# Level masks of the gated-linear-attention path: float32 in DRAM, staged through the arena and narrowed to uint8 on GpSimd

A Trainium2 kernel in raw Bass, reviewed for correctness before it was run.

## The reference

~~~python
import math
import jax, jax.numpy as jnp
from jax import lax
import numpy as np
D_MODEL = 2048
BATCH = 1
SEQ = 256
DEPTH = 1
D_MIX = D_MODEL
A_WIDTH = D_MIX // 2
A_HEADS = 8
A_HEAD_DIM = A_WIDTH // A_HEADS
IDX_HEADS = 16
IDX_DIM = 64
TOPK_MAX = 256
Q_BLOCK = 64
B_WIDTH = D_MIX - A_WIDTH
B_HEADS = 4
B_KEY_WIDTH = B_WIDTH // 2
B_DK = B_KEY_WIDTH // B_HEADS
B_DV = B_WIDTH // B_HEADS
GATE_RANK = 16
GATE_TEMP = 16.0
CHUNK = 64
NUM_BUCKETS = 32
MAX_DISTANCE = 128
EPS = 1e-6
IN_WIDTHS = (A_WIDTH, A_WIDTH, A_WIDTH, A_WIDTH,
             IDX_HEADS * IDX_DIM, IDX_DIM, IDX_HEADS,
             B_KEY_WIDTH, B_KEY_WIDTH, B_WIDTH, B_WIDTH,
             GATE_RANK)
IN_COLS = sum(IN_WIDTHS)
kernel_name = "hymba_dsa_gla_adaln_trunk"
def rmsnorm(x, g):
    x32 = x.astype(jnp.float32)
    r = x32 * lax.rsqrt(jnp.mean(x32 * x32, axis=-1, keepdims=True) + EPS)
    return (r * g.astype(jnp.float32)).astype(x.dtype)
def t5_bucket(dist):
    max_exact = NUM_BUCKETS // 2
    d = jnp.maximum(dist, 0)
    df = jnp.maximum(d, 1).astype(jnp.float32)
    large = max_exact + (jnp.log(df / max_exact) / math.log(MAX_DISTANCE / max_exact)
                         * (NUM_BUCKETS - max_exact)).astype(jnp.int32)
    large = jnp.minimum(large, NUM_BUCKETS - 1)
    return jnp.where(d < max_exact, d, large)
def dsa_attention(q, k, v, iq, ik, iw, rel_bias):
    bsz, T, H, dh = q.shape
    topk = min(TOPK_MAX, T // 4)
    nb = T // Q_BLOCK
    def blockify(a):
        return jnp.moveaxis(a.reshape((bsz, nb, Q_BLOCK) + a.shape[2:]), 1, 0)
    key_pos = jnp.arange(T, dtype=jnp.int32)
    ik32 = ik.astype(jnp.float32)
    iw32 = iw.astype(jnp.float32) * (IDX_HEADS ** -0.5 * IDX_DIM ** -0.5)
    gather = jax.vmap(lambda kb, ib: kb[ib])
    def one_block(args):
        qb, iqb, iwb, start = args
        qpos = start + jnp.arange(Q_BLOCK, dtype=jnp.int32)
        s = jnp.einsum('bqjd,bsd->bqsj', iqb.astype(jnp.float32), ik32)
        score = jnp.einsum('bqsj,bqj->bqs', jax.nn.relu(s), iwb)
        causal = key_pos[None, :] <= qpos[:, None]
        score = jnp.where(causal[None], score, -jnp.inf)
        _, idx = lax.top_k(score, topk)
        valid = idx <= qpos[None, :, None]
        ks = gather(k, idx)
        vs = gather(v, idx)
        logits = jnp.einsum('bqhd,bqkhd->bhqk', qb, ks,
                            preferred_element_type=jnp.float32) * (dh ** -0.5)
        bucket = t5_bucket(qpos[None, :, None] - idx)
        logits = logits + jnp.moveaxis(rel_bias.astype(jnp.float32)[bucket], -1, 1)
        logits = jnp.where(valid[:, None], logits, -jnp.inf)
        p = jax.nn.softmax(logits, axis=-1)
        return jnp.einsum('bhqk,bqkhd->bqhd', p.astype(v.dtype), vs)
    starts = jnp.arange(nb, dtype=jnp.int32) * Q_BLOCK
    out = lax.map(one_block, (blockify(q), blockify(iq), blockify(iw32), starts))
    return jnp.moveaxis(out, 0, 1).reshape(bsz, T, H, dh)
def gla_chunked(q, k, v, log_a):
    bsz, T, H, dk = q.shape
    dv = v.shape[-1]
    nc = T // CHUNK
    f32 = jnp.float32
    def chunks(a):
        return jnp.moveaxis(a.astype(f32).reshape((bsz, nc, CHUNK) + a.shape[2:]), 1, 0)
    tri = jnp.tril(jnp.ones((CHUNK, CHUNK), dtype=bool))[None, :, :, None, None]
    def step(S, inp):
        qc, kc, vc, gc = inp
        b = jnp.cumsum(gc, axis=1)
        b_last = b[:, -1]
        o_inter = jnp.einsum('bthk,bhkv->bthv', qc * jnp.exp(b), S)
        diff = b[:, :, None] - b[:, None, :]
        decay = jnp.exp(jnp.where(tri, diff, -jnp.inf))
        attn = jnp.einsum('bthk,bshk,btshk->bhts', qc, kc, decay)
        o_intra = jnp.einsum('bhts,bshv->bthv', attn, vc)
        k_dec = kc * jnp.exp(b_last[:, None] - b)
        S_new = jnp.exp(b_last)[..., None] * S + jnp.einsum('bshk,bshv->bhkv', k_dec, vc)
        return S_new, o_inter + o_intra
    S0 = jnp.zeros((bsz, H, dk, dv), f32)
    _, o = lax.scan(step, S0, (chunks(q), chunks(k), chunks(v), chunks(log_a)))
    return jnp.moveaxis(o, 0, 1).reshape(bsz, T, H, dv).astype(v.dtype)
def hybrid_layer(x, shift, scale, gate, norm_g, w_in, w_alpha_up, b_alpha, gla_g,
                 w_out, rel_bias):
    bsz, T, _ = x.shape
    h = rmsnorm(x, norm_g) * (1.0 + scale[:, None]) + shift[:, None]
    proj = jnp.einsum('btd,dc->btc', h, w_in)
    points = np.cumsum(IN_WIDTHS)[:-1].tolist()
    aq, ak, av, ag, iq, ik, iw, bq, bk, bv, bg, ba = jnp.split(proj, points, axis=-1)
    heads_a = lambda a: a.reshape(bsz, T, A_HEADS, A_HEAD_DIM)
    a_out = dsa_attention(heads_a(aq), heads_a(ak), heads_a(av),
                          iq.reshape(bsz, T, IDX_HEADS, IDX_DIM), ik, iw, rel_bias)
    a_out = a_out.reshape(bsz, T, A_WIDTH) * jax.nn.silu(ag)
    pre = jnp.einsum('btr,rk->btk', ba, w_alpha_up) + b_alpha
    log_a = jax.nn.log_sigmoid(pre.astype(jnp.float32)) / GATE_TEMP
    heads_k = lambda a: a.reshape(bsz, T, B_HEADS, B_DK)
    b_out = gla_chunked(heads_k(bq) * (B_DK ** -0.5), heads_k(bk),
                        bv.reshape(bsz, T, B_HEADS, B_DV), heads_k(log_a))
    b_out = rmsnorm(b_out, gla_g).reshape(bsz, T, B_WIDTH) * jax.nn.silu(bg)
    y = jnp.einsum('btc,cd->btd', jnp.concatenate([a_out, b_out], axis=-1), w_out)
    return x + gate[:, None] * y
def setup_inputs(seed: int = 0) -> dict:
    key = jax.random.key(seed)
    ks = jax.random.split(key, 12)
    f32 = jnp.float32
    nrm = lambda k, shape, s: jax.random.normal(k, shape, f32) * s
    return {
        "x": nrm(ks[0], (BATCH, SEQ, D_MODEL), 1.0),
        "c": nrm(ks[1], (BATCH, D_MODEL), 1.0),
        "w_ada": nrm(ks[2], (DEPTH, D_MODEL, 3 * D_MODEL), 0.5 * D_MODEL ** -0.5),
        "b_ada": nrm(ks[3], (DEPTH, 3 * D_MODEL), 0.02),
        "norm_g": 1.0 + nrm(ks[4], (DEPTH, D_MODEL), 0.02),
        "w_in": nrm(ks[5], (DEPTH, D_MODEL, IN_COLS), D_MODEL ** -0.5),
        "w_alpha_up": nrm(ks[6], (DEPTH, GATE_RANK, B_KEY_WIDTH), GATE_RANK ** -0.5),
        "b_alpha": nrm(ks[7], (DEPTH, B_KEY_WIDTH), 0.02),
        "gla_g": 1.0 + nrm(ks[8], (DEPTH, B_DV), 0.02),
        "w_out": nrm(ks[9], (DEPTH, D_MIX, D_MODEL), D_MIX ** -0.5),
        "rel_bias": nrm(ks[10], (NUM_BUCKETS, A_HEADS), 0.5),
        "final_g": 1.0 + nrm(ks[11], (D_MODEL,), 0.02),
    }
def reference(x, c, w_ada, b_ada, norm_g, w_in, w_alpha_up, b_alpha, gla_g, w_out,
              rel_bias, final_g):
    c_act = jax.nn.silu(c)
    for l in range(DEPTH):
        mod = jnp.einsum('bd,de->be', c_act, w_ada[l]) + b_ada[l]
        shift, scale, gate = jnp.split(mod, 3, axis=-1)
        x = hybrid_layer(x, shift, scale, gate, norm_g[l], w_in[l], w_alpha_up[l],
                         b_alpha[l], gla_g[l], w_out[l], rel_bias)
    return rmsnorm(x, final_g)
_drawn_inputs = setup_inputs
def setup_inputs(seed=0):
    import zlib
    import numpy as np
    out = dict(_drawn_inputs(seed))
    spreads = {}
    factors = {'b_ada': 3.811,
     'norm_g': 7.565,
     'b_alpha': 30.617,
     'gla_g': 33.376,
     'rel_bias': 3.618,
     'final_g': 8.644}
    for name, (base, spread) in spreads.items():
        noise = np.random.default_rng([zlib.crc32(name.encode()), seed]).standard_normal(out[name].shape)
        drawn = base * np.exp(spread * noise) if base else spread * noise
        out[name] = __import__('jax').numpy.asarray(drawn.astype(out[name].dtype))
    for name, factor in factors.items():
        out[name] = (out[name] * factor).astype(out[name].dtype)
    return out
~~~

## The kernel before

This version passed the check below.

Parts that the change does not touch are left out, as marked.

~~~python
from contextlib import ExitStack
import numpy as np
import concourse.bass as bass
from concourse import mybir
ALU = mybir.AluOpType
ACT = mybir.ActivationFunctionType
AX_X = mybir.AxisListType.X
F32 = mybir.dt.float32
F32R = mybir.dt.float32r
U8 = mybir.dt.uint8
P = 128
EPS = 1e-6
TOPK_MAX = 256
BUCKETS, MAX_DISTANCE = 32, 128
GATE_TEMP = 16.0
BLK = 512
CHUNK_KT = 2
RAW, SPLIT = 8, 4
ADA_SLOTS, ADA_KT, ADA_COLS = 5, 8, 256
SIDE_BANK = 4
CAUSAL_FILL = -3.0e38
TAKEN = -3.4e38
TAKEN_BELOW = -3.35e38
UNSELECTED = -1.0e30
def t5_bucket(dist):
    exact = BUCKETS // 2
    d = np.maximum(dist, 0)
    large = exact + (np.log(np.maximum(d, 1).astype(np.float32) / np.float32(exact))
                     / np.log(MAX_DISTANCE / exact) * (BUCKETS - exact)).astype(np.int32)
    return np.where(d < exact, d, np.minimum(large, BUCKETS - 1))
def constants(T):
    i = np.arange(P)
    ident = np.eye(P, dtype=np.float32)
    fill = np.where(i[None, :] > i[:, None], CAUSAL_FILL, 0.0).astype(np.float32)
    square = np.concatenate([ident, ident[::-1], fill], axis=1)
    dist = T - 1 - np.arange(T + P)
    onehot = (t5_bucket(dist)[None, :] == np.arange(BUCKETS)[:, None]).astype(np.float32)
    s, t = i[:, None], i[None, :]
    masks = [s == t] + [(s // (2 * m) == t // (2 * m)) & (s % (2 * m) < m) & (t % (2 * m) >= m)
                        for m in LEVELS]
    return square, onehot, np.stack(masks, 1).astype(np.uint8)
LEVELS = (64, 32, 16, 8, 4, 2, 1)
def build(nc, x, c, w_ada, b_ada, norm_g, w_in, w_alpha_up, b_alpha, gla_g, w_out, rel_bias,
          final_g, square, onehot, masks, band_scratch, out):
    T, D = x.shape
    KT = D // P
    NKP = KT // CHUNK_KT
    TT = T // P
    HA, DA = rel_bias.shape[1], P
    A_W = HA * DA
    RANK, B_KW = w_alpha_up.shape
    HB, DK = B_KW // P, P
    DV = gla_g.shape[0]
    B_W = HB * DV
    IH, ID = 16, 64
    TOPK = min(TOPK_MAX, T // 4)
    assert (T, D, DK * HB, TT) == (256, 2048, 512, 2) and A_W == B_W == 1024
    AQ, AK, AV, AG = (n * A_W for n in range(4))
    IQ = 4 * A_W
    IK = IQ + IH * ID
    BQ = IK + ID + IH
    BK = BQ + B_KW
    BV = BK + B_KW
    BG = BV + B_W
    BA = BG + B_W
    NAR = ID + IH + RANK
    EARLY = (IQ, IQ + BLK, BK)
    BLOCKS = (BQ, BV, BV + BLK, AQ, AQ + BLK, AK, AK + BLK, AV, AV + BLK, AG, AG + BLK,
              BG, BG + BLK)
    B_BQ, B_BV, B_AQ, B_AK, B_AV, B_AG, B_BG = 0, 1, 3, 5, 7, 9, 11
    NIN, NOUT = len(BLOCKS), D // BLK
    E0 = len(EARLY) * NKP
    CHUNKS = E0 + (NIN + NOUT) * NKP
    HALF = NKP // 2
    STEPS = 2 * (NIN + NOUT)
    def names(stem, n):
        return [f"{stem}{i}" for i in range(n)]
    PLAN = {
        0: [(n, "A") for n in names("T_iq0_", 2) + ["T_nar"]],
# ... lines 80 to 103 left out
    GATE_SUMS = {21: [0], 22: [1], 23: [2], 24: [3], 25: [4], 26: [5], 27: [6], 28: [7, 8], 29: [9, 10],
                 30: [11, 12], 31: [13, 14], 32: [15]}
    sum_step = {n: s for s, ns in GATE_SUMS.items() for n in ns}
    GATE_LOADS = {}
    for n, s in sum_step.items():
        GATE_LOADS.setdefault(max(s - 1, sum_step[n - 3] + 1 if n >= 3 else 0), []).append(n)
    GATE_STEPS = {23: 0, 25: 1, 27: 2, 29: 3, 30: 4, 31: 5, 32: 6, 33: 7}
    for s, j in GATE_STEPS.items():
        PLAN.setdefault(s, []).append((f"gate{j}", "V"))
    USES = [u for s in sorted(PLAN) for u in PLAN[s]]
    ORDER = {name: i for i, (name, _) in enumerate(USES)}
    DRAINER = dict(USES)
    def drained_count(name):
        return sum(1 for n, d in USES[:ORDER[name] + 1] if d == DRAINER[name])
    with ExitStack() as ctx:
        def sb(name, shape, dt=F32):
            return ctx.enter_context(nc.sbuf_tensor(name, shape, dt))
        def sem(name):
            return ctx.enter_context(nc.semaphore(name))
# ... lines 123 to 134 left out
        ident, flip, fill = sq[:, 0:P], sq[:, P:2 * P], sq[:, 2 * P:3 * P]
        lvl_mask = sb("lvl_mask", [P, 1 + len(LEVELS), P], U8)
        NROWS = 3 * KT + HB
        small = sb("small", [P, 344])
        at = [0]
        def tiny(n):
            at[0] += n
            assert at[0] <= 344
            return small[:, at[0] - n:at[0]]
        c_raw, c_act = tiny(KT), tiny(KT)
        cols = tiny(NROWS)
        mod = tiny(4)
        half = tiny(1)
        stats = tiny(8)
        iws = tiny(TT * IH)
        top8 = tiny(TT * 8)
        lmax, nmax, rsum, rinv = tiny(16), tiny(16), tiny(16), tiny(16)
        gss, gms, grs = tiny(8), tiny(8), tiny(8)
        zss, zsum, zrs = tiny(8), tiny(2), tiny(2)
        gla_gb = sb("gla_gb", [P, DV])
        KW = 256
        arena = sb("arena", [P, 72 * KW])
        def place(kib, words):
            o = int(kib * KW)
            return arena[:, o:o + words]
        ada = [place(8 * i, ADA_KT * ADA_COLS).rearrange("p (k n) -> p k n", k=ADA_KT) for i in range(ADA_SLOTS)]
        xT = place(40, KT * T).rearrange("p (k t) -> p k t", k=KT)
        acc = [place(56 + i, ADA_COLS) for i in range(4)]
        nar_raw = place(60, KT * NAR).rearrange("p (k n) -> p k n", k=KT)
        x_nat = raw[:, 4:8, :, :].rearrange("p a k n -> p (a k n)").rearrange("p (t d) -> p t d", t=TT)
        x_junk = place(40, D)
        rows = place(67, P)
        onehot_sb = place(68.25, T + P)
        relb = place(69.75, HA)
        stage = [place(4 * i, TT * BLK).rearrange("p (t n) -> p t n", t=TT) for i in range(3)]
        relu = [place(8 + 1.5 * i, 3 * P) for i in range(2)]
        iqT = place(12, 8 * T).rearrange("p (c t) -> p c t", c=8)
        bkT, bqT = place(20, HB * T), place(24, HB * T)
        cum = place(28, HB * T)
        expo = [place(32, HB * T), place(36, HB * T)]
        qk = [place(40, HB * T), place(44, HB * T)]
        attn = place(48, 3 * BLK).rearrange("p (b n) -> p b n", b=3)
        bv = place(54, TT * B_W).rearrange("p (t n) -> p t n", t=TT)
        score = place(62, 3 * P)
        select = place(63.5, 3 * P)
        nst = place(65, TT * 160).rearrange("p (t n) -> p t n", t=TT)
        ikT = place(66.25, T)
        baT = place(67.25, T)
        band_sb = place(70, T + P)
        qT = place(12, HA * T).rearrange("p (h t) -> p h t", h=HA)
        kT = place(20, HA * T).rearrange("p (h t) -> p h t", h=HA)
        o_b = place(28, TT * B_W).rearrange("p (t n) -> p t n", t=TT)
        prob = place(36, HA * 3 * P).rearrange("p (h n) -> p h n", h=HA)
        v_a = place(54, TT * A_W).rearrange("p (t n) -> p t n", t=TT)
        probT = place(0, HA * 3 * P).rearrange("p (h n) -> p h n", h=HA)
        silu_a = place(12, TT * A_W).rearrange("p (t n) -> p t n", t=TT)
        mix_a = place(20, TT * A_W).rearrange("p (t n) -> p t n", t=TT)
        silu_b = [place(4 * i, TT * BLK).rearrange("p (t n) -> p t n", t=TT) for i in range(2)]
        gate_slot = [place(36 + 8 * i, ADA_KT * ADA_COLS).rearrange("p (k n) -> p k n", k=ADA_KT) for i in range(2)]
        gate_slot.append(hankel[:, :, :].rearrange("p h t -> p (h t)").rearrange("p (k n) -> p k n", k=ADA_KT))
        gate_acc = [place(62 + i, ADA_COLS) for i in range(8)]
# ... lines 196 to 198 left out
        w_alpha = sb("w_alpha", [RANK, B_KW])
        ones = sb("ones", [P, P])
        bank = [ctx.enter_context(nc.psum_tensor(f"bank{i}", [P, BLK], F32)) for i in range(8)]
        ADA_BANK, NAR_BANK = 7, 6
        def side(name):
            return bank[SIDE_BANK + ORDER[name] % 4]
        x_in, c_in, rows_in, square_in, tables_in, nar_in = (
            sem(n) for n in ("x_in", "c_in", "rows_in", "square_in", "tables_in", "nar_in"))
        raw_in = [sem(f"raw_in{i}") for i in range(RAW)]
        ada_in = [sem(f"ada_in{i}") for i in range(ADA_SLOTS)]
        gate_in = [sem(f"gate_in{i}") for i in range(3)]
        band_out, hankel_in, x_again, fin_in, gate_bias_in = (
            sem(n) for n in ("band_out", "hankel_in", "x_again", "fin_in", "gate_bias_in"))
        out_done = sem("out_done")
        hi_made, lo_made, chunk_used = sem("hi_made"), sem("lo_made"), sem("chunk_used")
        nar_hi_made, nar_lo_made, nar_done = sem("nar_hi_made"), sem("nar_lo_made"), sem("nar_done")
        early_drained, block_drained = sem("early_drained"), sem("block_drained")
        x_squared, x_rstd, x_normed, xT_filled, xT_drained = (
            sem(n) for n in ("x_squared", "x_rstd", "x_normed", "xT_filled", "xT_drained"))
        c_acted, cols_filled, cols_made = sem("c_acted"), sem("cols_filled"), sem("cols_made")
        scale_used, shift_used, scale_summed = sem("scale_used"), sem("shift_used"), sem("scale_summed")
        mod_filled, mod_read = sem("mod_filled"), sem("mod_read")
        h_made, h_hi_made, h_lo_made = sem("h_made"), sem("h_hi_made"), sem("h_lo_made")
        side_filled, drained_act, drained_dve = sem("side_filled"), sem("drained_act"), sem("drained_dve")
        iws_made, pre_made, cum_made = sem("iws_made"), sem("pre_made"), sem("cum_made")
        ones_made = sem("ones_made")
        expo_made, decay_made, level_made = sem("expo_made"), sem("decay_made"), sem("level_made")
        relu_used, select_made = sem("relu_used"), sem("select_made")
        gss_made, grs_made, o_b_made = sem("gss_made"), sem("grs_made"), sem("o_b_made")
        nmax_made, prob_made, rinv_made = sem("nmax_made"), sem("prob_made"), sem("rinv_made")
        silu_a_made, mix_a_made, silu_b_made, mix_b_made = (
            sem(n) for n in ("silu_a_made", "mix_a_made", "silu_b_made", "mix_b_made"))
        mixT_hi_made = sem("mixT_hi_made")
        gate_used, gate_summed = sem("gate_used"), sem("gate_summed")
        z_made, z_squared, zsum_made, z_rstd, z_scaled = (
            sem(n) for n in ("z_made", "z_squared", "zsum_made", "z_rstd", "z_scaled"))
        act_step, dve_step, pool_step = sem("act_step"), sem("dve_step"), sem("pool_step")
        def wait_drained(eng, name):
            eng.wait_ge(drained_act if DRAINER[name] == "A" else drained_dve, drained_count(name))
        def wait_filled(eng, name):
            eng.wait_ge(side_filled, ORDER[name] + 1)
        def chunk_source(g):
            if g < E0:
                kp, c0 = g // len(EARLY), EARLY[g % len(EARLY)]
            else:
                blk, kp = divmod(g - E0, NKP)
                c0 = BLOCKS[blk] if blk < NIN else (blk - NIN) * BLK
            w = w_in if g < E0 + NIN * NKP else w_out
            r0 = kp * CHUNK_KT * P
            return w[r0:r0 + CHUNK_KT * P, c0:c0 + BLK].rearrange("(k p) n -> p k n", p=P)
        def ada_source(col0, half_):
            v = w_ada.rearrange("(p k) n -> p k n", k=KT)
            return v[:, half_ * ADA_KT:(half_ + 1) * ADA_KT, col0:col0 + ADA_COLS]
        block = ctx.enter_context(nc.Block())
        @block.sync
        def _(sp):
            sp.dma_start(x_nat, x.rearrange("(t p) d -> p t d", p=P)).then_inc(x_in, 16)
            sp.dma_start(c_raw, c.rearrange("(p k) -> p k", k=KT)).then_inc(c_in, 16)
            sp.dma_start(sq[:, :], square).then_inc(square_in, 16)
            sp.dma_start(rows[0:KT, :], norm_g.rearrange("(k p) -> k p", p=P)).then_inc(rows_in, 16)
            sp.dma_start(rows[KT:3 * KT, :], b_ada[0:2 * D].rearrange("(k p) -> k p", p=P)).then_inc(rows_in, 16)
            sp.dma_start(rows[3 * KT:NROWS, :], b_alpha.rearrange("(k p) -> k p", p=P)).then_inc(rows_in, 16)
            def load_raw(g):
                if g >= RAW:
                    sp.wait_ge(lo_made, g - RAW + 1)
                elif g >= 4:
                    sp.wait_ge(xT_filled, 8)
                sp.dma_start(raw[:, g % RAW, :, :], chunk_source(g)).then_inc(raw_in[g % RAW], 16)
            def load_ada(n):
                kp, r = divmod(n, 4)
                if n >= ADA_SLOTS:
                    pk, pr = divmod(n - ADA_SLOTS, 4)
                    if pr < 2:
                        sp.wait_ge(scale_used, 2 * pk + pr + 1)
                    else:
                        sp.wait_ge(shift_used, 2 * pk + pr - 1)
                col0 = (D if r < 2 else 0) + kp * ADA_COLS
                sp.dma_start(ada[n % ADA_SLOTS], ada_source(col0, r % 2)).then_inc(ada_in[n % ADA_SLOTS], 16)
            for kp in range(NKP):
                for r in range(4):
                    load_ada(4 * kp + r)
                for j in range(len(EARLY)):
                    load_raw(len(EARLY) * kp + j)
                if kp == 0:
                    narrow = ((0, IK, ID + IH), (ID + IH, BA, RANK))
                    for o, c0, n in narrow:
                        sp.dma_start(nar_raw[:, :, o:o + n],
                                     w_in[:, c0:c0 + n].rearrange("(k p) n -> p k n", p=P)).then_inc(nar_in, 16)
                    sp.dma_start(lvl_mask[:, :, :], masks).then_inc(tables_in, 16)
                    sp.dma_start(w_alpha[:, :], w_alpha_up).then_inc(tables_in, 16)
                    sp.dma_start(gla_gb[:, :], gla_g.partition_broadcast(P)).then_inc(tables_in, 16)
                    sp.dma_start(onehot_sb[0:BUCKETS, :], onehot).then_inc(tables_in, 16)
                    sp.dma_start(relb[0:BUCKETS, :], rel_bias).then_inc(tables_in, 16)
                    sp.dma_start(gate_b[:, :], b_ada[2 * D:3 * D].partition_broadcast(P)).then_inc(gate_bias_in, 16)
            for s in range(STEPS):
                for i in range(HALF):
                    load_raw(E0 + HALF * s + i)
            for i in range(2 * TT):
                t, hf = divmod(i, 2)
                sp.wait_ge(z_scaled, i + 1)
                sp.dma_start(out[t * P:(t + 1) * P, hf * D // 2:(hf + 1) * D // 2],
                             z[:, t, hf * D // 2:(hf + 1) * D // 2]).then_inc(out_done, 16)
            sp.wait_ge(out_done, 16 * 2 * TT)
        @block.gpsimd
        def _(pool):
            pool.memset(ones[:, :], 1.0).then_inc(ones_made, 1)
            pool.memset(half, -0.5).then_inc(pool_step, 1)
            pool.wait_ge(pool_step, 1)
            steps = [1]
            def link(ins):
                steps[0] += 1
                ins.then_inc(pool_step, 1)
                pool.wait_ge(pool_step, steps[0])
            def rsqrt_mean(out_, sums, mean, n, done):
                link(pool.tensor_scalar(mean, sums, 1.0 / n, EPS, ALU.mult, ALU.add))
                w = sums.shape[1]
                pool.tensor_tensor(out_, mean, half.to_broadcast([P, w]), ALU.pow).then_inc(done, 1)
            pool.wait_ge(x_squared, TT)
            rsqrt_mean(stats[:, 4:6], stats[:, 0:2], stats[:, 2:4], D, x_rstd)
            pool.wait_ge(cum_made, 1)
            cv = cum.rearrange("p (h t u) -> p h t u", h=HB, t=TT)
            ev = expo[0].rearrange("p (h t u) -> p h t u", h=HB, t=TT)
            pool.tensor_copy(ev[:, :, 1, :], cv[:, :, 1, :])
            pool.tensor_tensor(ev[:, :, 0, :], cv[:, :, 0, P - 1:P].to_broadcast([P, HB, P]), cv[:, :, 0, :],
                               ALU.subtract).then_inc(expo_made, 1)
            for i, m in enumerate(LEVELS):
                if i >= 1:
                    pool.wait_ge(level_made, i)
                n = HB * T // (2 * m)
                lv = cum.rearrange("p (n two m) -> p n two m", two=2, m=m)
                le = expo[(i + 1) % 2].rearrange("p (n two m) -> p n two m", two=2, m=m)
                last = lv[:, :, 0, m - 1:m].to_broadcast([P, n, m])
                pool.tensor_tensor(le[:, :, 1, :], lv[:, :, 1, :], last, ALU.subtract)
                pool.tensor_tensor(le[:, :, 0, :], last, lv[:, :, 0, :], ALU.subtract).then_inc(expo_made, 1)
            pool.wait_ge(gss_made, TT * HB)
            rsqrt_mean(grs, gss, gms, DV, grs_made)
            pool.wait_ge(zsum_made, 1)
            rsqrt_mean(zrs, zsum, stats[:, 6:8], D, z_rstd)
        @block.scalar
        def _(act):
            steps = [0]
            def link(ins):
                steps[0] += 1
                ins.then_inc(act_step, 1)
                act.wait_ge(act_step, steps[0])
# ... lines 344 to 375 left out
            for kp in range(NKP):
                act.wait_ge(h_made, kp + 1)
                k0 = kp * CHUNK_KT
                act.activation(h_hi[:, k0:k0 + CHUNK_KT, :], xT[:, k0:k0 + CHUNK_KT, :], ACT.Copy).then_inc(h_hi_made, 1)
                for j in range(len(EARLY)):
                    make_hi(len(EARLY) * kp + j)
            for i in range(HALF):
                make_hi(E0 + i)
# ... lines 384 to 414 left out
                    wait_filled(act, f"{stem}{i}")
                    act.activation(hi_dst[:, 2 * i:2 * i + 2, :].rearrange("p c t -> p (c t)"), side(f"{stem}{i}")[:, :],
                                   ACT.Copy).then_inc(mixT_hi_made, 1)
            def z_squares(blk):
                for t in range(TT):
                    act.wait_ge(z_made, 2 * blk + t + 1)
                    ins = act.activation(junk, z[:, t, blk * BLK:(blk + 1) * BLK], ACT.Square,
                                         accum_out=zss[:, 4 * t + blk:4 * t + blk + 1])
                    ins.then_inc(z_squared, 1)
                    act.wait_ge(z_squared, 2 * blk + t + 1)
            for s in range(STEPS):
                if s == 27:
                    act.wait_ge(chunk_used, E0 + NIN * NKP)
                    mixT_hi("mixB", h_hi[:, KT // 2:KT, :], 0)
                if s > 0:
                    for i in range(HALF):
                        make_hi(E0 + HALF * s + i)
                for n in GATE_LOADS.get(s, ()):
                    if n == 0:
                        wait_filled(act, "pt7")
                    if n >= 3:
                        act.wait_ge(gate_used, n - 2)
                    act.dma_start(gate_slot[n % 3], ada_source(2 * D + n // 2 * ADA_COLS, n % 2)
                                  ).then_inc(gate_in[n % 3], 16)
                if s == 1:
                    drain_turned("T_iq0_", iqT, 0)
                    wait_filled(act, "T_nar")
                    act.activation(ikT, side("T_nar")[:, 0:T], ACT.Copy)
                    act.activation(baT[0:RANK, :], side("T_nar")[0:RANK, T:2 * T], ACT.Copy).then_inc(drained_act, 1)
                if s == 2:
                    drain_turned("T_iq1_", iqT, 4)
                    drain_turned("T_bk_", bkT.rearrange("p (c t) -> p c t", c=HB), 0)
                    drain_block(B_BQ, lambda t: stage[0][:, t, :])
                if s == 3:
                    for i in range(2):
                        wait_filled(act, f"pre{i}")
                        for j in range(2):
                            hd = 2 * i + j
                            ins = act.activation(cum[:, hd * T:(hd + 1) * T], side(f"pre{i}")[:, j * T:(j + 1) * T],
                                                 ACT.Identity, bias=cols[:, 3 * KT + hd:3 * KT + hd + 1])
                        ins.then_inc(drained_act, 1)
                    wait_drained(act, "pre1")
                    link(act.activation(expo[0], cum, ACT.Abs))
                    link(act.activation(expo[0], expo[0], ACT.Exp, scale=-1.0))
                    act.activation(expo[0], expo[0], ACT.Ln, bias=1.0).then_inc(pre_made, 1)
                    wait_filled(act, "band")
                    act.activation(band_sb[0:HA, :], side("band")[0:HA, 0:T + P], ACT.Copy).then_inc(drained_act, 1)
                    wait_drained(act, "band")
                    act.dma_start(band_scratch, band_sb[0:HA, :]).then_inc(band_out, 16)
                if s == 4:
                    drain_turned("T_bq_", bqT.rearrange("p (c t) -> p c t", c=HB), 0, scale=DK ** -0.5)
# ... lines 466 to 543 left out
        def _(dve):
            steps = [0]
            def mark(ins):
                steps[0] += 1
                ins.then_inc(dve_step, 1)
                return steps[0]
            def link(ins):
                dve.wait_ge(dve_step, mark(ins))
# ... lines 552 to 583 left out
            for kp in range(NKP):
# ... lines 585 to 593 left out
                    dve.wait_ge(nar_hi_made, 1)
                    dve.tensor_tensor(nar_lo, nar_raw, nar_hi, ALU.subtract).then_inc(nar_lo_made, 1)
                    dve.wait_ge(xT_drained, 8)
                dve.wait_ge(mod_filled, kp + 1)
                pm = bank[ADA_BANK][:, 4 * kp:4 * kp + 4].rearrange("p (a k) -> p a k", a=2)
                bias = cols[:, KT:3 * KT].rearrange("p (a k) -> p a k", a=2)[:, :, 2 * kp:2 * kp + 2]
                dve.tensor_tensor(mod.rearrange("p (a k) -> p a k", a=2), pm, bias, ALU.add).then_inc(mod_read, 1)
                dve.wait_ge(mod_read, kp + 1)
                link(dve.tensor_tensor(mod[:, 0:2], mod[:, 0:2], cols[:, 2 * kp:2 * kp + 2], ALU.mult))
                k0 = kp * CHUNK_KT
                for i in range(CHUNK_KT):
                    ins = dve.tensor_scalar(xT[:, k0 + i, :], xT[:, k0 + i, :], mod[:, i:i + 1], mod[:, 2 + i:3 + i],
                                            ALU.mult, ALU.add)
                ins.then_inc(h_made, 1)
                dve.wait_ge(h_made, kp + 1)
                dve.wait_ge(h_hi_made, kp + 1)
                dve.tensor_tensor(h_lo[:, k0:k0 + CHUNK_KT, :], xT[:, k0:k0 + CHUNK_KT, :],
                                  h_hi[:, k0:k0 + CHUNK_KT, :], ALU.subtract).then_inc(h_lo_made, 1)
                for j in range(len(EARLY)):
                    make_lo(len(EARLY) * kp + j)
            iws_v = iws.rearrange("p (t j) -> p t j", t=TT)
            parts = ((0, 0, P), (1, P, 3 * P))
            def start_scores():
                dve.wait_ge(early_drained, 5)
                dve.wait_ge(square_in, 16)
                dve.wait_ge(tables_in, 16 * 5)
                dve.tensor_scalar(iws_v, nst[:, :, 2 * ID:2 * ID + IH], IH ** -0.5 * ID ** -0.5, None, ALU.mult
                                  ).then_inc(iws_made, 1)
                dve.memset(score[:, P:2 * P], 0.0)
                dve.tensor_copy(score[:, 0:P], fill)
                link(dve.tensor_copy(score[:, 2 * P:3 * P], fill))
                dve.wait_ge(iws_made, 1)
            def add_heads(lo, hi):
                for j in range(lo, hi):
                    wait_drained(dve, f"idx{j}")
                    if j > 0:
                        dve.wait_ge(relu_used, j)
                    for t, c0, c1 in parts:
                        ins = dve.scalar_tensor_tensor(out=score[:, c0:c1], in0=relu[j % 2][:, c0:c1],
                                                       scalar=iws_v[:, t, j:j + 1], in1=score[:, c0:c1],
                                                       op0=ALU.mult, op1=ALU.add)
                    ins.then_inc(relu_used, 1)
            def topk_rounds(n):
                for _ in range(n):
                    for t, c0, c1 in parts:
                        m1 = mark(dve.max(top8[:, 8 * t:8 * t + 8], score[:, c0:c1]))
                    dve.wait_ge(dve_step, m1)
                    for t, c0, c1 in parts:
                        m2 = mark(dve.match_replace(score[:, c0:c1], top8[:, 8 * t:8 * t + 8], score[:, c0:c1], TAKEN))
                    dve.wait_ge(dve_step, m2)
            def make_select():
# ... lines 645 to 657 left out
            def level(i):
                m = P if i == 0 else LEVELS[i - 1]
                dve.wait_ge(decay_made, i + 1)
                if i >= 2:
                    wait_filled(dve, "cross" if i == 2 else f"L{LEVELS[i - 3]}_1")
                if i == 0:
                    wait_drained(dve, "T_bq_1")
# ... lines 665 to 668 left out
            def take_level(name, t, lvl):
                wait_filled(dve, name)
                hv = lambda a: a.rearrange("p (h t) -> p h t", h=HB)
                dve.copy_predicated(hv(attn[:, t, :]), lvl_mask[:, lvl, :].unsqueeze(1).to_broadcast([P, HB, P]),
                                    hv(side(name)[:, :])).then_inc(drained_dve, 1)
                wait_drained(dve, name)
# ... lines 675 to 732 left out
                        mk = mark(dve.tensor_tensor(tmp, bank[b][:, :], gate_b[:, cs], ALU.mult))
                    else:
                        dve.tensor_tensor(tmp, bank[b][:, :], gate_b[:, cs], ALU.mult)
                dve.wait_ge(dve_step, mk)
                for t in range(TT):
                    dve.tensor_tensor(z[:, t, cs], z[:, t, cs], silu_b[0][:, t, :], ALU.add).then_inc(z_made, 1)
                dve.wait_ge(z_made, 2 * blk + 2)
            for s in range(STEPS):
                if s == 27:
                    mixT_lo("mixB", h_hi[:, KT // 2:KT, :], h_lo[:, KT // 2:KT, :], 4)
                for i in range(HALF):
                    make_lo(E0 + HALF * s + i)
                if s == 1:
                    start_scores()
                if s == 4:
                    cumulate()
                    add_heads(0, 2)
                if s == 5:
                    add_heads(2, 6)
                if s == 6:
                    add_heads(6, 10)
                if s == 7:
                    level(0)
                    add_heads(10, 14)
                if s == 8:
                    take_level("diag0", 0, 0)
                    take_level("diag1", 1, 0)
                    level(1)
                    add_heads(14, 16)
                    dve.wait_ge(relu_used, IH)
                if s == 9:
                    wait_filled(dve, "cross")
                    dve.tensor_copy(attn[:, 2, :], side("cross")[:, :]).then_inc(drained_dve, 1)
                    take_level("L64_0", 0, 1)
                    take_level("L64_1", 1, 1)
                    level(2)
                    topk_rounds(1)
                if s == 10:
                    take_level("L32_0", 0, 2)
                    take_level("L32_1", 1, 2)
                    level(3)
                    level(4)
                    topk_rounds(1)
                if s == 11:
                    for m in (16, 8):
                        for t in range(TT):
                            take_level(f"L{m}_{t}", t, 1 + LEVELS.index(m))
                    level(5)
                    topk_rounds(1)
                if s == 12:
                    take_level("L4_0", 0, 5)
# ... lines 784 to 787 left out
                if s == 13:
                    for m in (2, 1):
                        for t in range(TT):
                            take_level(f"L{m}_{t}", t, 1 + LEVELS.index(m))
                    topk_rounds(1)
                if s in (14, 15, 16):
# ... lines 794 to 842 left out
        def _(pe):
            def three(out_, hi, lo, whi, wlo, first, last):
                pe.matmul(out_, hi, whi, start=first, stop=False, skip_group_check=True)
                pe.matmul(out_, hi, wlo, start=False, stop=False, skip_group_check=True)
                return pe.matmul(out_, lo, whi, start=False, stop=last, skip_group_check=True)
            def use_chunk(g, kp, banks, s_hi, s_lo):
                pe.wait_ge(lo_made, g + 1)
# ... lines 850 to 856 left out
            def fill_side(name):
                if ORDER[name] >= 4:
                    wait_drained(pe, USES[ORDER[name] - 4][0])
                return side(name)
            def turn(stem, st, idn=ident):
                for i in range(2):
# ... lines 863 to 882 left out
            for kp in range(NKP):
# ... lines 884 to 897 left out
                pe.wait_ge(scale_used, 2 * kp + 2)
                pe.wait_ge(ones_made, 1)
                for ct in range(2):
                    for i in range(2):
# ... lines 902 to 904 left out
                pe.wait_ge(h_lo_made, kp + 1)
                for j in range(len(EARLY)):
                    use_chunk(len(EARLY) * kp + j, kp, 2 * j, lambda k: h_hi[:, k, :], lambda k: h_lo[:, k, :])
                if kp == 0:
                    pe.wait_ge(nar_lo_made, 1)
# ... lines 910 to 930 left out
            def level_products(i):
                pe.wait_ge(level_made, i + 1)
                for t in range(TT):
                    tile = lambda hd: qkv[i % 2][:, hd, t * P:(t + 1) * P]
                    pair_products(f"L{LEVELS[i - 1]}_{t}", tile, tile)
            def turn_mix(stem, src):
                for i in range(4):
# ... lines 938 to 943 left out
            for s in range(STEPS):
# ... lines 945 to 955 left out
                if s == 26:
                    wait_drained(pe, "mixA3")
                if s == 27:
                    wait_drained(pe, "mixB3")
                if blk < NIN:
                    s_hi, s_lo = (lambda k: h_hi[:, k, :]), (lambda k: h_lo[:, k, :])
                else:
                    s_hi = lambda k: a_hi[:, k, :] if k < KT // 2 else h_hi[:, k, :]
                    s_lo = lambda k: a_lo[:, k, :] if k < KT // 2 else h_lo[:, k, :]
                for i in range(HALF):
                    use_chunk(E0 + s * HALF + i, second * HALF + i, 2 * (blk % 2), s_hi, s_lo)
                if s == 0:
                    pe.wait_ge(early_drained, 7)
                    pe.wait_ge(mod_read, NKP)
                    turn("T_iq0_", stage[0])
                    b = fill_side("T_nar")
                    for t in range(TT):
                        pe.transpose(b[:, t * P:(t + 1) * P], nst[:, t, 0:2 * ID], ident)
                        ins = pe.transpose(b[0:RANK, T + t * P:T + (t + 1) * P], nst[:, t, 2 * ID + IH:160], ident)
                    ins.then_inc(side_filled, 1)
                if s == 1:
                    turn("T_iq1_", stage[1])
                    turn("T_bk_", stage[2])
                if s == 2:
                    wait_drained(pe, "T_nar")
                    pe.wait_ge(tables_in, 16 * 5)
                    for i in range(2):
                        b = fill_side(f"pre{i}")
                        for j in range(2):
                            hd = 2 * i + j
                            ins = pe.matmul(b[:, j * T:(j + 1) * T], w_alpha[:, hd * DK:(hd + 1) * DK], baT[0:RANK, :],
                                            start=True, stop=True)
                        ins.then_inc(side_filled, 1)
                    b = fill_side("band")
                    pe.matmul(b[0:HA, 0:T + P], relb[0:BUCKETS, :], onehot_sb[0:BUCKETS, :], start=True, stop=True
                              ).then_inc(side_filled, 1)
                if s == 3:
                    pe.wait_ge(block_drained, B_BQ + 1)
                    turn("T_bq_", stage[0])
                    wait_drained(pe, "T_iq1_1")
                    index_heads(0, 2)
                if s in (4, 5, 6):
                    index_heads(4 * s - 14, 4 * s - 10)
                if s == 7:
                    index_heads(14, 16)
                    for t in range(TT):
                        pair_products(f"diag{t}", lambda hd: bkv[:, hd, t * P:(t + 1) * P],
                                      lambda hd: bqv[:, hd, t * P:(t + 1) * P])
                if s == 8:
                    pe.wait_ge(level_made, 1)
                    pair_products("cross", lambda hd: qkv[0][:, hd, 0:P], lambda hd: qkv[0][:, hd, P:T])
# ... lines 1007 to 1081 left out
_INS = ["x", "c", "w_ada", "b_ada", "norm_g", "w_in", "w_alpha_up", "b_alpha", "gla_g", "w_out", "rel_bias", "final_g"]
def kernel(**inputs):
# ... lines 1084 to 1089 left out
    for name in _INS:
# ... lines 1091 to 1094 left out
        args.append(nc.dram_tensor(f"in_{name}", a.shape, _mybir.dt.from_np(a.dtype), kind="ExternalInput").ap())
    T, D = inputs["x"].shape[1:]
    for name, a in zip(("square", "onehot", "masks"), constants(T)):
        arrays[f"const_{name}"] = a
        args.append(nc.dram_tensor(f"const_{name}", a.shape, _mybir.dt.from_np(a.dtype), kind="ExternalInput").ap())
    args.append(nc.dram_tensor("band_scratch", (inputs["rel_bias"].shape[1], T + P), _mybir.dt.float32,
                               kind="Internal").ap())
    args.append(nc.dram_tensor("out", (T, D), _mybir.dt.float32, kind="ExternalOutput").ap())
    build(nc, *args)
    r = _run(nc, [arrays], core_ids=[0])
    return r.results[0]["out"].reshape(1, T, D)
~~~

## The change

The triangular level masks reach the chip as float32 instead of uint8. The Scalar queue loads them into a 4 KiB arena window that is idle between the AdaLN weight slots and the second decay buffer. GpSimd then converts them into the resident uint8 `lvl_mask` that the predicated copies use. New semaphores `masks_in` and `masks_made` carry the handoffs, and `tables_in` now counts four loads instead of five.

~~~diff
--- before.py
+++ after.py
@@ -37,9 +37,9 @@
     onehot = (t5_bucket(dist)[None, :] == np.arange(BUCKETS)[:, None]).astype(np.float32)
     s, t = i[:, None], i[None, :]
     masks = [s == t] + [(s // (2 * m) == t // (2 * m)) & (s % (2 * m) < m) & (t % (2 * m) >= m)
                         for m in LEVELS]
-    return square, onehot, np.stack(masks, 1).astype(np.uint8)
+    return square, onehot, np.stack(masks, 1).astype(np.float32)
 LEVELS = (64, 32, 16, 8, 4, 2, 1)
 def build(nc, x, c, w_ada, b_ada, norm_g, w_in, w_alpha_up, b_alpha, gla_g, w_out, rel_bias,
           final_g, square, onehot, masks, band_scratch, out):
     T, D = x.shape
@@ -166,8 +166,9 @@
         rows = place(67, P)
         onehot_sb = place(68.25, T + P)
         relb = place(69.75, HA)
         stage = [place(4 * i, TT * BLK).rearrange("p (t n) -> p t n", t=TT) for i in range(3)]
+        masks_wide = place(36, (1 + len(LEVELS)) * P)
         relu = [place(8 + 1.5 * i, 3 * P) for i in range(2)]
         iqT = place(12, 8 * T).rearrange("p (c t) -> p c t", c=8)
         bkT, bqT = place(20, HB * T), place(24, HB * T)
         cum = place(28, HB * T)
@@ -220,9 +221,9 @@
         mod_filled, mod_read = sem("mod_filled"), sem("mod_read")
         h_made, h_hi_made, h_lo_made = sem("h_made"), sem("h_hi_made"), sem("h_lo_made")
         side_filled, drained_act, drained_dve = sem("side_filled"), sem("drained_act"), sem("drained_dve")
         iws_made, pre_made, cum_made = sem("iws_made"), sem("pre_made"), sem("cum_made")
-        ones_made = sem("ones_made")
+        ones_made, masks_in, masks_made = sem("ones_made"), sem("masks_in"), sem("masks_made")
         expo_made, decay_made, level_made = sem("expo_made"), sem("decay_made"), sem("level_made")
         relu_used, select_made = sem("relu_used"), sem("select_made")
         gss_made, grs_made, o_b_made = sem("gss_made"), sem("grs_made"), sem("o_b_made")
         nmax_made, prob_made, rinv_made = sem("nmax_made"), sem("prob_made"), sem("rinv_made")
@@ -283,9 +284,8 @@
                     narrow = ((0, IK, ID + IH), (ID + IH, BA, RANK))
                     for o, c0, n in narrow:
                         sp.dma_start(nar_raw[:, :, o:o + n],
                                      w_in[:, c0:c0 + n].rearrange("(k p) n -> p k n", p=P)).then_inc(nar_in, 16)
-                    sp.dma_start(lvl_mask[:, :, :], masks).then_inc(tables_in, 16)
                     sp.dma_start(w_alpha[:, :], w_alpha_up).then_inc(tables_in, 16)
                     sp.dma_start(gla_gb[:, :], gla_g.partition_broadcast(P)).then_inc(tables_in, 16)
                     sp.dma_start(onehot_sb[0:BUCKETS, :], onehot).then_inc(tables_in, 16)
                     sp.dma_start(relb[0:BUCKETS, :], rel_bias).then_inc(tables_in, 16)
@@ -314,8 +314,10 @@
                 w = sums.shape[1]
                 pool.tensor_tensor(out_, mean, half.to_broadcast([P, w]), ALU.pow).then_inc(done, 1)
             pool.wait_ge(x_squared, TT)
             rsqrt_mean(stats[:, 4:6], stats[:, 0:2], stats[:, 2:4], D, x_rstd)
+            pool.wait_ge(masks_in, 16)
+            pool.tensor_copy(lvl_mask[:, :, :].rearrange("p l t -> p (l t)"), masks_wide).then_inc(masks_made, 1)
             pool.wait_ge(cum_made, 1)
             cv = cum.rearrange("p (h t u) -> p h t u", h=HB, t=TT)
             ev = expo[0].rearrange("p (h t u) -> p h t u", h=HB, t=TT)
             pool.tensor_copy(ev[:, :, 1, :], cv[:, :, 1, :])
@@ -436,8 +438,9 @@
                         act.wait_ge(gate_used, n - 2)
                     act.dma_start(gate_slot[n % 3], ada_source(2 * D + n // 2 * ADA_COLS, n % 2)
                                   ).then_inc(gate_in[n % 3], 16)
                 if s == 1:
+                    act.dma_start(masks_wide, masks.rearrange("s l t -> s (l t)")).then_inc(masks_in, 16)
                     drain_turned("T_iq0_", iqT, 0)
                     wait_filled(act, "T_nar")
                     act.activation(ikT, side("T_nar")[:, 0:T], ACT.Copy)
                     act.activation(baT[0:RANK, :], side("T_nar")[0:RANK, T:2 * T], ACT.Copy).then_inc(drained_act, 1)
@@ -615,9 +618,9 @@
             parts = ((0, 0, P), (1, P, 3 * P))
             def start_scores():
                 dve.wait_ge(early_drained, 5)
                 dve.wait_ge(square_in, 16)
-                dve.wait_ge(tables_in, 16 * 5)
+                dve.wait_ge(tables_in, 16 * 4)
                 dve.tensor_scalar(iws_v, nst[:, :, 2 * ID:2 * ID + IH], IH ** -0.5 * ID ** -0.5, None, ALU.mult
                                   ).then_inc(iws_made, 1)
                 dve.memset(score[:, P:2 * P], 0.0)
                 dve.tensor_copy(score[:, 0:P], fill)
@@ -754,8 +757,9 @@
                 if s == 7:
                     level(0)
                     add_heads(10, 14)
                 if s == 8:
+                    dve.wait_ge(masks_made, 1)
                     take_level("diag0", 0, 0)
                     take_level("diag1", 1, 0)
                     level(1)
                     add_heads(14, 16)
@@ -977,9 +981,9 @@
                     turn("T_iq1_", stage[1])
                     turn("T_bk_", stage[2])
                 if s == 2:
                     wait_drained(pe, "T_nar")
-                    pe.wait_ge(tables_in, 16 * 5)
+                    pe.wait_ge(tables_in, 16 * 4)
                     for i in range(2):
                         b = fill_side(f"pre{i}")
                         for j in range(2):
                             hd = 2 * i + j
~~~

## The check

The check is the build for the chip, then a run in the instruction-level simulator with its race detector on. The run must end, and the outputs must be finite and agree with the reference within bounds. The ways it can end:

A. it passes
B. a data race: two accesses to the same memory (SBUF, PSUM or DRAM) that nothing orders, a PSUM bank conflict among them
C. a semaphore race: a wait that different increments can meet, or an increment or clear that is not ordered with a wait and can change what the wait sees
D. deadlock or hang: instructions wait on each other for ever, whether the build finds the cycle, the simulator stops, or the run times out
E. NaN or inf turns up in an output or on the way
F. wrong values: finite, but they differ from the reference by more than the check allows
G. a read of memory that was never written or still holds another tile's data, or an access out of bounds
H. the build refuses the kernel: no space, an operand or instruction that the hardware rules do not allow, or a check of the builder such as low-precision accumulation
I. the chip stops the program with an error

## The review, before the run

**Placement.** `masks_wide = place(36, (1 + len(LEVELS)) * P)` is 8 × 128 = 1024 words, so it covers KiB 36 to 40. Four other users share those bytes.
- `ada[4]` covers 32 to 40.
- `expo[1]` covers 36 to 40 exactly.
- Much later, `prob` and `gate_slot[0]` start at 36.

`xT` and `x_junk` start at 40, and `stage` ends at 12, so neither overlaps.

**Against `ada[4]`.** There are 32 loads over 5 slots, and slot 4 is filled by n = 4, 9, 14, 19, 24 and 29. The last, n = 29, has kp = 7 and r = 1, so it is a scale half whose use makes `scale_used` 16. PE waits `scale_used, 2 * kp + 2` = 16 before the kp = 7 modulation sums. DVE waits `mod_filled` 8 and then raises `h_made` to 8. ACT waits `h_made, kp + 1` = 8 before its step loop. The DMA at `s == 1` therefore follows the last reader of `ada[4]`, and that reader had waited for the last load. Safe.

**DMA to conversion.** One DMA adds 16 to `masks_in`, and Pool waits for 16. The source `[128, 8, 128]` flattens to `[128, 1024]`, float32 on both sides, so HWDGE does no cast. All 128 partitions and all words are written. Safe.

**Conversion to use.** Pool writes all of `lvl_mask` and raises `masks_made`. DVE waits for 1 at `s == 8`, before `take_level("diag0", 0, 0)`, the first visible reader. Later levels follow on the same engine. The values 0.0 and 1.0 convert exactly to uint8, so the predicate is unchanged.

**Against `expo[1]`: the least trusted place.** Pool reads `masks_wide` and later overwrites the same bytes in the level loop at i = 0 with `le = expo[1]`. No semaphore wait covers the copy's completion: `cum_made` comes from DVE at step 4, which has not yet waited for `masks_made`. Only Pool's program order separates the read from the write.

Both instructions cover the same partitions, so each Q7 core reads its own 16 partitions before it overwrites them. The Trainium skill (GPSIMD Engine Reference) says a core starts the next instruction when it has finished its share. The hazard it describes is reading what another core wrote, which is not this case. Two other Pool instructions also stand between. The order is sound on the machine; a detector that demanded a semaphore for a same-engine write after read would object.

The DMA's own write is ordered before `expo[1]` by Pool's `masks_in` wait. ACT's visible work at step 3 touches only `expo[0]`. The body of `cumulate` is not shown; scratch use of `expo[1]` there would race with the copy. The values scanned come from `cum` and `expo[0]`, so this is unlikely.

**Counts.** The remaining `tables_in` loads are `w_alpha`, `gla_gb`, `onehot_sb` and `relb`: 4 × 16 = 64. Both visible waits, in `start_scores` and in PE step 2, ask for `16 * 4`. A leftover wait for 80 in hidden code would hang. The Pool block is fully shown and has none, and ACT has no evident need for these tables.

**Deadlock.** Pool now blocks on `masks_in` between `x_rstd` and `cum_made`. It owes nobody anything in that interval, because the next thing needed from it follows step 4. ACT issues the DMA at step 1 without waiting on Pool's copy. DVE's step 8 wait depends only on that copy. No cycle.

**Build.** The GpSimd copy runs SBUF to SBUF with a float32-to-uint8 cast and equal flattened shapes, with no PSUM operand. The DRAM dtype follows `a.dtype`. Two more semaphores stay below the 256 on the core, of which some are reserved.

**Numerics.** The arithmetic is untouched.

A 68%, B 22%, C 1%, D 3%, E 1%, F 2%, G 1%, H 2%, I 0%.

Forecast: A.

## The result

The version failed with a data race.

~~~text
RaceCondition: Single-core race (core 0)
WRITE(arena) without proper synchronization with prior op READ(arena) which is Pool instruction #10, but this WRITE is only synchronized with Pool instructions through #9.
Prior Instruction I-459 :  PL TensorCopy wait:S[masks_in]>=16 out=[dt.uint8@lvl_mask_set:[[1024, 128], [1, 1024]]] in=[dt.float32@arena_set+9216:[[18432, 128], [1, 1024]]]  update:S[masks_made]++1
Current Instruction I-463 :  PL TensorTensor out=[dt.float32@arena_set+9280:[[18432, 128], [128, 8], [1, 64]]] in=[dt.float32@arena_set+7232:[[18432, 128], [128, 8], [1, 64]], dt.float32@arena_set+7231:[[18432, 128], [128, 8], [0, 64]]] op=AluOpType.subtract 
~~~

## The repair

A later version passed the same check. Against the failing version:

~~~diff
--- before.py
+++ after.py
@@ -311,18 +311,19 @@
                 pool.wait_ge(pool_step, steps[0])
             def rsqrt_mean(out_, sums, mean, n, done):
                 link(pool.tensor_scalar(mean, sums, 1.0 / n, EPS, ALU.mult, ALU.add))
                 w = sums.shape[1]
                 pool.tensor_tensor(out_, mean, half.to_broadcast([P, w]), ALU.pow).then_inc(done, 1)
             pool.wait_ge(x_squared, TT)
             rsqrt_mean(stats[:, 4:6], stats[:, 0:2], stats[:, 2:4], D, x_rstd)
             pool.wait_ge(masks_in, 16)
             pool.tensor_copy(lvl_mask[:, :, :].rearrange("p l t -> p (l t)"), masks_wide).then_inc(masks_made, 1)
+            pool.wait_ge(masks_made, 1)
             pool.wait_ge(cum_made, 1)
             cv = cum.rearrange("p (h t u) -> p h t u", h=HB, t=TT)
             ev = expo[0].rearrange("p (h t u) -> p h t u", h=HB, t=TT)
             pool.tensor_copy(ev[:, :, 1, :], cv[:, :, 1, :])
             pool.tensor_tensor(ev[:, :, 0, :], cv[:, :, 0, P - 1:P].to_broadcast([P, HB, P]), cv[:, :, 0, :],
                                ALU.subtract).then_inc(expo_made, 1)
             for i, m in enumerate(LEVELS):
                 if i >= 1:
                     pool.wait_ge(level_made, i)
~~~

## Why

**The overlapping bytes.** The change places the float32 masks with `masks_wide = place(36, (1 + len(LEVELS)) * P)`. With `KW = 256` this starts at word 36 × 256 = 9216 and runs for 8 × 128 = 1024 words. `expo[1]` is `place(36, HB * T)`, which is also word 9216 and 4 × 256 = 1024 words. The two views are the same memory.

**The prior read.** Pool reads `masks_wide` in `pool.tensor_copy(lvl_mask[:, :, :]..., masks_wide).then_inc(masks_made, 1)`. The tool prints it as I-459, with input `arena_set+9216:[[18432, 128], [1, 1024]]`.

**The current write.** I-463 writes `arena_set+9280:[[18432, 128], [128, 8], [1, 64]]`. This is the first `tensor_tensor` of the level loop at i = 0.
- There m = 64 and n = 4 × 256 / 128 = 8, and `le` is a view of `expo[1]`.
- `le[:, :, 1, :]` therefore starts at 9216 + 64 = 9280.
- The inputs agree: `cum` is at 28 × 256 = 7168, so `lv[:, :, 1, :]` starts at 7232 and the `last` column, m − 1 = 63, is at 7231.

**Why nothing orders them.** After the copy, Pool meets one semaphore wait before that write: `pool.wait_ge(cum_made, 1)`. The i = 0 trip skips `level_made` because of `if i >= 1`. DVE runs `cumulate()` at step 4 and waits for `masks_made` only at step 8. So `cum_made` says nothing about the copy.

The message says the write is synchronised with Pool instructions only through #9, and the copy is #10. This fits a chain through other engines that covers Pool work before the copy, such as the `x_rstd` increment, and stops there. The detector does not take program order on Pool as proof that the copy has finished reading.

**Extent.** The second write of i = 0, into `le[:, :, 0, :]`, had the same gap. Pool's next write to `expo[1]`, at i = 2, waits for `level_made` 2. If `level(1)` raises that value, as the visible calls suggest, it comes after DVE's `masks_made` wait at step 8, so that write is ordered.

**The repair.** It adds one line, `pool.wait_ge(masks_made, 1)`, directly after the copy. The copy's own increment raises `masks_made`, so Pool passes only when the copy is complete, and every later Pool write is ordered behind the read. This is a real completion wait on the producing instruction, so it cures the missing edge rather than hiding it. `masks_made` receives one increment and is never cleared in the code shown, so Pool and DVE can both wait for 1. The repaired version passed the same check.

The rest of the change needed no mending: the float32 table, the placement, the DMA on the Scalar queue, the `16 * 4` counts and DVE's wait at step 8 all stand in the passing version.

**Not settled.** The output does not show how the tool numbers Pool instructions, so #9 is not tied to a line here. A separate window for `masks_wide`, apart from `expo[1]`, would also remove the conflict if space allows (not run).

## On a chip

Probably only the checker objects: both instructions cover the same 128 partitions, and by the Trainium skill (GPSIMD Engine Reference) each Q7 core serves its own 16 partitions and starts the next instruction when it has finished its share. The hazard stated there is reading what a different core wrote, which does not occur here. That page gives no explicit guarantee for a write after a read within one core, and nothing shown ran this on a chip.

## The review in hindsight

The review found the exact pair of accesses and called it "the least trusted place". It wrote "Only Pool's program order separates the read from the write" and noted that a detector demanding a semaphore for it would object. It then forecast A with 22% on B.

The step that went wrong was to let "The order is sound on the machine" decide the forecast, although that statement is probably right for a chip. The check is the simulator with its race detector on, so the question was whether a semaphore edge exists, and the review had already shown that none does. The argument about Q7 cores and the two Pool instructions in between could not close that.

The kernel shows which standard it keeps. In several visible places an engine waits on a semaphore that it raised itself before it touches bytes that an earlier instruction of its own used. Pool's `link` waits on `pool_step`. DVE has `dve.wait_ge(relu_used, j)` after raising `relu_used` itself. ACT has `act.wait_ge(z_squared, 2 * blk + t + 1)` between instructions that rewrite `junk`, where no value is carried over in `junk`. The new copy had no such wait: its `masks_made` was awaited only by DVE, and no chain led from there back to Pool before the i = 0 writes.

## What to carry to other kernels

When a change gives a buffer a second tenant by aliasing a scratch window, list each write of the other tenant and find the semaphore wait that covers the completion of the new reader. In this hand-synchronised kernel the race detector did not count program order on Pool as that edge, even for a write after a read. When a review finds that only Pool's program order separates two conflicting SBUF accesses, it should either find a chain of waits through other engines or forecast the race; waiting on the reader's own completion semaphore closed it here.
